# A change to a kernel

A Trainium2 kernel in Tile. Each change is traced through the code before it is run; then its result is given, and at the end why.

## The inputs

From the reference program:

~~~python
D_MODEL = 1024
BATCH = 1
SEQ = 1024
DEPTH = 1
SSM_D_INNER = D_MODEL
SSM_HEAD_DIM = 64
SSM_HEADS = SSM_D_INNER // SSM_HEAD_DIM
SSM_GROUPS = 4
SSM_D_STATE = 128
SSM_CONV = 4
SSM_CHUNK = 128
SSM_CONV_DIM = SSM_D_INNER + 2 * SSM_GROUPS * SSM_D_STATE
SB_HEAD_DIM = 128
SB_HEADS = 4
SB_QBLK = 128
NSA_HEAD_DIM = 64
NSA_Q_HEADS = 8
NSA_KV_HEADS = 2
CMP_STRIDE = 16
CMP_LEN = 2 * CMP_STRIDE
SEL_BLOCK = 64
N_SEL = 8
WINDOW = 512
NSA_QBLK = 32
D_FF = 11 * D_MODEL // 4
FFN_CONV = 3
NORM_EPS = 1e-6
NEG = -1e30
BIG = 1e30
IN_SPLIT_SIZES = (SSM_D_INNER, SSM_CONV_DIM, SSM_HEADS, 3 * SB_HEADS * SB_HEAD_DIM,
                  NSA_Q_HEADS * NSA_HEAD_DIM, 6 * NSA_KV_HEADS * NSA_HEAD_DIM, 3 * NSA_Q_HEADS, 3 * D_MODEL)
D_IN = sum(IN_SPLIT_SIZES)
kernel_name = "hybrid_ssd_stickbreak_nsa_block"
~~~

The reference program's inputs, by name, type and shape:

~~~text
x: float32 [1, 1024, 1024]
pre_mix_norm: float32 [1, 1024]
w_in: float32 [1, 1024, 9000]
ssm_conv_w: float32 [1, 4, 2048]
ssm_conv_b: float32 [1, 2048]
ssm_dt_bias: float32 [1, 16]
ssm_a_log: float32 [1, 16]
ssm_d: float32 [1, 16]
ssm_norm: float32 [1, 1024]
cmp_pos_k: float32 [1, 32, 64]
cmp_w1_k: float32 [1, 2048, 64]
cmp_w2_k: float32 [1, 64, 64]
cmp_pos_v: float32 [1, 32, 64]
cmp_w1_v: float32 [1, 2048, 64]
cmp_w2_v: float32 [1, 64, 64]
w_br_ssm: float32 [1, 1024, 1024]
w_br_sb: float32 [1, 512, 1024]
w_br_nsa: float32 [1, 512, 1024]
w_out: float32 [1, 1024, 1024]
post_mix_norm: float32 [1, 1024]
pre_ffn_norm: float32 [1, 1024]
ffn_w_up: float32 [1, 1024, 5632]
ffn_conv_w: float32 [1, 3, 5632]
ffn_conv_b: float32 [1, 5632]
ffn_w_down: float32 [1, 2816, 1024]
post_ffn_norm: float32 [1, 1024]
~~~

## The kernel

This version passes the check below. Parts that the changes do not touch are left out, as marked.

~~~python
import itertools
from contextlib import ExitStack
import numpy as np
import concourse.bass as bass
import concourse.tile as tile
from concourse import mybir
from concourse._compat import with_exitstack
F32 = mybir.dt.float32
R32 = mybir.dt.float32r
BF = mybir.dt.bfloat16
AF = mybir.ActivationFunctionType
OP = mybir.AluOpType
AX = mybir.AxisListType.X
PSUM = bass.MemoryType.PSUM
DRAM = bass.MemoryType.DRAM
T = 1024
DM = 1024
EPS = 1e-6
NEG = -1e30
# ... lines 20 to 22 left out
PV_PRE, PV_FFN, PV_SSM, PV_D, PV_CW, PV_CB, PV_FW, PV_FB, PV_PM, PV_PF = np.cumsum(
    [0, 8, 8, 8, 8, 64, 16, 132, 44, 8]).tolist()
PV_N = PV_PF + 8
C_ID, C_TI, C_MD, C_ME, C_TS, C_NT, C_NO = [128 * i for i in range(7)]
C_N = 7 * 128
def consts():
# ... lines 29 to 42 left out
    aug = np.zeros((2, 64, T), f)
# ... lines 44 to 64 left out
    add = np.where(valid, np.where(forced, f(1e30), f(0)), f(NEG)).astype(f)
# ... lines 66 to 69 left out
def layout(a):
# ... lines 71 to 92 left out
    wfm = units(w, np.concatenate(cols))
# ... lines 94 to 110 left out
    up = g["ffn_w_up"]
    dn = g["ffn_w_down"]
    dns = [units(dn[c * 128:(c + n) * 128], ar(DM)) for c, n in DOWN]
    out.update(
        xT=np.ascontiguousarray(x.T), wfm=wfm, pv=np.ascontiguousarray(pv),
        hv=np.ascontiguousarray(np.stack([g["ssm_dt_bias"], g["ssm_a_log"]])),
        pos=np.ascontiguousarray(np.tile(np.stack([g["cmp_pos_k"], g["cmp_pos_v"]]).transpose(2, 0, 1), (2, 1, 1))
                                 .reshape(128, 64)),
        w1=np.ascontiguousarray(np.stack([g["cmp_w1_k"], g["cmp_w1_v"]]).reshape(2, 32, 64, 64)
                                .transpose(0, 2, 1, 3)),
        w2=np.ascontiguousarray(np.stack([g["cmp_w2_k"], g["cmp_w2_v"]])),
        wb_ssm=units(g["w_br_ssm"], ar(DM)), wb_sb=units(g["w_br_sb"], ar(DM)),
        wb_nsa=units(g["w_br_nsa"], ar(DM)), wo=units(g["w_out"], ar(DM)),
# ... lines 124 to 141 stand in the diff
    dram = ctx.enter_context(tc.tile_pool(name="scratch", reuse_waits="tile", bufs=1, space=DRAM))
    wp = ctx.enter_context(tc.tile_pool(name="w", reuse_waits="tile", bufs=1))
    TABLE = "natural_log_exp_and_others"
    nc.scalar.preload_act_table_set(TABLE)
    tab = cp.tile([128, C_N], F32, name="tab")
    pv = cp.tile([128, PV_N], F32, name="pv")
    ones = cp.tile([128, 128], F32, name="ones")
    V.memset(ones, 1.0)
    ident = tab[:, C_ID:C_ID + 128]
    tri_i = tab[:, C_TI:C_TI + 128]
    rtab = cp.tile([128, 384], R32, name="rtab")
    tri_s_r, neg_tri_r, neg_one_r = [rtab[:, 128 * i:128 * (i + 1)] for i in range(3)]
    def rsqrt_mean(r, v, ps, n):
        V.tensor_scalar(v, ps, 1.0 / n, EPS, op0=OP.mult, op1=OP.add)
        act(r, v, AF.Ln)
        act(r, r, AF.Exp, scale=-0.5)
        V.tensor_tensor(v, v, r, op=OP.mult)
        V.tensor_tensor(v, v, r, op=OP.mult)
        V.tensor_scalar(v, v, -0.5, 1.5, op0=OP.mult, op1=OP.add)
        V.tensor_tensor(r, r, v, op=OP.mult)
    def sigmoid(dst, src):
        act(dst, src, AF.Exp, scale=-1.0)
        act(dst, dst, AF.Ln, bias=1.0)
        act(dst, dst, AF.Exp, scale=-1.0)
    def pvc(base, i, n=1):
        return pv[:, base + i:base + i + n]
    scr = {}
    def scratch(name, shape):
        scr[name] = dram.tile(shape, F32, name=name, tag=name)
        return scr[name]
    y_d = scratch("y_d", [16 * 128, T])
    g_d = scratch("g_d", [24 * 128, T])
# ... lines 174 to 187 stand in the diff
        out = []
        for h in halves:
            ps = pool.tile([128, 512], F32, name="dense", tag="dense")
            for k in range(nk):
                s = slice(k * 128, (k + 1) * 128)
                for a, b in ((hi, 0), (hi, 1), (lo, 0)):
# ... lines 194 to 199 stand in the diff
        n = len(taps) - 1
        act(o[:, hs(h)], ps, AF.Identity, bias=bias, scale=taps[0])
        if h == 0:
            V.tensor_copy(halo[:, :n], ps[:, 512 - n:])
        for d in range(1, n + 1):
            V.scalar_tensor_tensor(o[:, h * 512 + d:(h + 1) * 512], ps[:, :512 - d], taps[d],
                                   o[:, h * 512 + d:(h + 1) * 512], op0=OP.mult, op1=OP.add)
            if h == 1:
                V.scalar_tensor_tensor(o[:, 512:512 + d], halo[:, n - d:n], taps[d], o[:, 512:512 + d],
                                       op0=OP.mult, op1=OP.add)
    st1 = ctx.enter_context(ExitStack())
    hp = st1.enter_context(tc.tile_pool(name="hT", reuse_waits="tile", bufs=1))
    h_hi = hp.tile([128, 8, T], R32, name="h_hi")
    h_lo = hp.tile([128, 8, T], R32, name="h_lo")
    psd = st1.enter_context(tc.tile_pool(name="psd", reuse_waits="tile", bufs=2, space=PSUM))
    psa = st1.enter_context(tc.tile_pool(name="psa", reuse_waits="tile", bufs=1, space=PSUM))
    def h_rhs(k, h):
        s = slice(h * 512, (h + 1) * 512)
        return h_hi[:, k, s], h_lo[:, k, s]
    PS_BUFS = dict(s=2, t=2, o=1, b=1)
    def ps_(tag, dt=F32):
        return psa.tile([128, 512], dt, name="ps_" + tag, tag=tag, bufs=PS_BUFS[tag])
    def ps_s():
        return ps_("s")
    def ps_t():
# ... lines 225 to 232 stand in the diff
    tmw = start.enter_context(tc.tile_pool(name="tm_w", side="right", reuse_waits="tile", bufs=1))
    n1 = ExitStack()
    n1p = n1.enter_context(tc.tile_pool(name="n1", side="right", reuse_waits="tile", bufs=1))
    def load_x(h):
        xs = []
        for k in range(8):
            x = n1p.tile([128, 512], F32, name=f"x{k}", bufs=2)
            nc.sync.dma_start(x, A["xT"][k * 128:(k + 1) * 128, hs(h)])
            xs.append(x)
        return xs
    def norm(h, xs):
        ps = psd.tile([128, 512], F32, name="dense", tag="dense")
        for k in range(8):
            sq = n1p.tile([128, 512], F32, name="sq", bufs=2)
# ... lines 247 to 255 left out
    def load_tm(ci):
        ws = []
        n = 2 * (TM_CHUNKS[ci][1] - TM_CHUNKS[ci][0])
        for p in range(4):
            raw = tmw.tile([128, 592], F32, name="traw", bufs=2)[:, :n]
            nc.sync.dma_start(raw, A[f"wtm{ci}"][p])
            hi = tmw.tile([128, 592], R32, name="thi", bufs=4)[:, :n]
            lo = tmw.tile([128, 592], R32, name="tlo", bufs=4)[:, :n]
# ... lines 264 to 268 left out
    nc.sync.dma_start(pv, A["pv"])
# ... lines 270 to 272 left out
    nc.sync.dma_start(tab, A["c_tab"])
    norm(1, xs[1])
    n1.close()
    V.tensor_copy(rtab, tab[:, C_TS:C_TS + 384])
    U_CMP, U_SB, U_SSM, U_GATE = 0, 2, 14, 38
    def unit_steps(u, evict):
        w = load_w(A["wfm"][u], 1024)
        for h in range(2):
# ... lines 281 to 286 stand in the diff
        def take(self, n):
            for _ in itertools.islice(self.g, n):
                pass
        def rest(self):
# ... lines 291 to 307 stand in the diff
    nsa_stage(nc, tc, nsa, locals(), start)
    nsa.close()
    sb = ExitStack()
    sb_stage(nc, tc, sb, locals())
    sb.close()
    ssd = ExitStack()
# ... lines 314 to 322 left out
def nsa_stage(nc, tc, es, env, start):
    E = L(env)
    A, act, V, P, mm, tr, fl = E.A, E.act, E.V, E.P, E.mm, E.tr, E.fl
    ident, ps_s, ps_t, ps_o, ps_b, ps_tb = E.ident, E.ps_s, E.ps_t, E.ps_o, E.ps_b, E.ps_tb
    kp = es.enter_context(tc.tile_pool(name="nsa_k", reuse_waits="tile", bufs=1))
    qtm = kp.tile([128, 8, 512], F32, name="qtm")
    V1 = kp.tile([128, 8, 2, 2, 65], F32, name="V1")
    sg = kp.tile([128, 8, 24], F32, name="sg")
    KC = [kp.tile([128, 128], F32, name=f"KC{g}") for g in range(2)]
    VC = [kp.tile([128, 128], F32, name=f"VC{g}") for g in range(2)]
# ... lines 333 to 346 left out
    wk = early.enter_context(tc.tile_pool(name="nsa_w", side="right", reuse_waits="tile", bufs=1))
# ... lines 348 to 351 left out
    def token_major(ci, ws):
        n = TM_CHUNKS[ci][1] - TM_CHUNKS[ci][0]
        for t in range(8):
            ps = (ps_s, ps_t)[t % 2]() if ci == 0 else ps_s()
            for k in range(8):
                hi, lo = ws[k // 2]
# ... lines 358 to 375 left out
    for s in range(2):
# ... lines 377 to 388 left out
        def evict(h, ps):
            for b in range(2):
                V.tensor_tensor(kk[b][:, :, h * 32:(h + 1) * 32], ps.rearrange("p (c l) -> p l c", l=16),
                                pos[:, s, b * 16:(b + 1) * 16, None].to_broadcast([128, 16, 32]), op=OP.add)
        for _ in E.unit_steps(E.U_CMP + s, evict):
# ... lines 394 to 401 left out
        pt = ps_b()
# ... lines 403 to 407 left out
        for g in range(2):
            dst = (KC if s == 0 else VC)[g]
# ... lines 410 to 424 left out
    kg = es.enter_context(tc.tile_pool(name="nsa_kg", reuse_waits="tile", bufs=1))
    K1s = [[kg.tile([128, T], R32, name=f"K1_{g}_{a}") for a in range(2)] for g in range(2)]
    K2s = [[kg.tile([128, T], R32, name=f"K2_{g}_{a}") for a in range(2)] for g in range(2)]
# ... lines 428 to 432 left out
    def keys(g):
        K1, K2 = K1s[g], K2s[g]
# ... lines 435 to 453 left out
    nc.sync.dma_start(hv, bass.AP(tensor=A["hv"].tensor, offset=A["hv"].offset, ap=[[0, 128], [16, 2], [1, 16]]))
    dz = wk.tile([128, 8, 16], F32, name="dz")
    V.tensor_tensor(dz, dtr[:, :, 0:16], hv[:, 0:1, :].to_broadcast([128, 8, 16]), op=OP.add)
    da = wk.tile([128, 8, 16], F32, name="da")
    act(da, dz, AF.Abs)
    act(da, da, AF.Exp, scale=-1.0)
    act(da, da, AF.Ln, bias=1.0)
# ... lines 461 to 473 stand in the diff
    start.close()
    wk = es.enter_context(tc.tile_pool(name="nsa_q", reuse_waits="tile", bufs=2))
    def compressed(g, i):
        qs = qtm[:, i, g * 256:(g + 1) * 256]
        pq = ps_b()
        for a in range(2):
# ... lines 480 to 485 stand in the diff
        bias = wk.tile([128, 256], F32, name="cbias")
        nc.sync.dma_start(bias, A["c_bias"][g * 8 + i])
        p = wk.tile([128, 4, 64], F32, name="cp")
        pf = p.rearrange("p h n -> p (h n)")
        V.tensor_tensor(pf, ps, bias, op=OP.add)
        m4 = wk.tile([128, 8], F32, name="m4")
        V.tensor_reduce(m4[:, :4], p, axis=AX, op=OP.max)
        V.tensor_tensor(p, p, m4[:, :4, None].to_broadcast([128, 4, 64]), op=OP.subtract)
        act(pf, pf, AF.Exp)
        V.tensor_reduce(m4[:, 4:8], p, axis=AX, op=OP.add)
        V.reciprocal(m4[:, 4:8], m4[:, 4:8])
        V.tensor_tensor(p, p, m4[:, 4:8, None].to_broadcast([128, 4, 64]), op=OP.mult)
        if i == 0:
            V.tensor_scalar(pf, pf, some, None, op0=OP.mult)
        aug = wk.tile([128, 4, 32], BF, name="aug", bufs=3)
        P.memset(aug, 0.0)
        P.tensor_copy(aug[:, :, 0:3], qa[:, i, g * 4:(g + 1) * 4, :])
        if i >= 4:
            imp = wk.tile([128, 64], F32, name="imp")
            V.tensor_reduce(imp, p.rearrange("p h n -> p n h"), axis=AX, op=OP.add)
            im = wk.tile([128, 16], F32, name="im")
            iv = imp.rearrange("p (b r) -> p b r", r=4)
            V.tensor_reduce(im, iv, axis=AX, op=OP.add)
            V.tensor_tensor(im[:, 0:15], im[:, 0:15], iv[:, 1:16, 0], op=OP.add)
            V.tensor_tensor(im, im, fa[:, i, 0, :], op=OP.mult)
            V.tensor_tensor(im, im, fa[:, i, 1, :], op=OP.add)
            top = wk.tile([128, 8], F32, name="top")
            V.max(top, im)
            left = wk.tile([128, 16], F32, name="left")
# ... lines 515 to 536 stand in the diff
            tr(p1[:, h * 128:(h + 1) * 128], qd[:, h].rearrange("p a d -> p (a d)"), ident)
# ... lines 538 to 553 stand in the diff
                parts = [(lo, hi)] if hi - lo <= 512 else [(lo, lo + (hi - lo) // 256 * 128),
                                                          (lo + (hi - lo) // 256 * 128, hi)]
                for n, (c0, c1) in enumerate(parts):
                    pm = ps_t()
                    w = c1 - c0
                    edge = a == 1 and i >= 4 and c0 == lo
                    last = c1 == hi
                    mm(pm[:, :w], Q1[0:96, h * 128:(h + 1) * 128], K1[a][0:96, c0:c1], start=True,
                       stop=not (edge or last))
                    if edge:
                        mm(pm[:, 0:128], ident_b, mask_e, start=False, stop=not last)
# ... lines 565 to 570 stand in the diff
        MM = wk.tile([128, 4, 32], BF, name="MM")
        P.memset(MM, 0.0)
# ... lines 573 to 594 stand in the diff
                                channel_multiplier=-1)
            elif a == 1 and kb == i - 4:
# ... lines 597 to 660 stand in the diff
    A, act, V, P, mm, tr, fl = E.A, E.act, E.V, E.P, E.mm, E.tr, E.fl
    ident, ps_s, ps_t, ps_o, ps_b = E.ident, E.ps_s, E.ps_t, E.ps_o, E.ps_b
    hd = es.enter_context(tc.tile_pool(name="sb_h", reuse_waits="tile", bufs=2))
    wk = es.enter_context(tc.tile_pool(name="sb_w", reuse_waits="tile", bufs=2))
    def project(h, res):
        q_hi = hd.tile([128, T], R32, name="q_hi")
        q_lo = hd.tile([128, T], R32, name="q_lo")
        k_hi = hd.tile([128, T], R32, name="k_hi")
        k_lo = hd.tile([128, T], R32, name="k_lo")
        v = hd.tile([128, 8, 128], F32, name="v")
        res.extend((q_hi, q_lo, k_hi, k_lo, v))
        def ev_q(c, ps):
            s = E.hs(c)
# ... lines 674 to 679 left out
        def ev_v(c, ps):
            vT = hd.tile([128, 512], F32, name="vT")
            act(vT, ps, AF.Copy)
            pt = E.psd.tile([128, 512], F32, name="dense", tag="dense")
# ... lines 684 to 689 left out
    def chain(h, c, ps_z, ps_out, q_hi, q_lo, k_hi, k_lo, v):
        def tl(nm, dt=F32, bufs=None):
            return wk.tile([128, 512], dt, name=nm, tag=f"{nm}{c}", bufs=bufs)
        po = ps_out()
# ... lines 694 to 696 left out
        for kb in range(top, -1, -1):
            j = kb - 4 * c
            c0 = min(max(j, 0) * 128, 256)
            qs = slice(c * 512 + c0, (c + 1) * 512)
            ks = slice(kb * 128, (kb + 1) * 128)
            dg = slice(c0, (j + 1) * 128)
            def strict(x):
                if j >= 0:
                    P.affine_select(x[:, dg], x[:, dg], pattern=[[1, (j + 1) * 128 - c0]], compare_op=OP.is_ge,
                                    fill=0.0, base=c0 - 128 * j - 1, channel_multiplier=-1)
            pz = ps_z()
# ... lines 708 to 721 left out
            for n, (l, r) in enumerate(terms):
                mm(pz[:, c0:], l, r[:, c0:], start=False, stop=n == len(terms) - 1, skip_group_check=True)
            if kb > 0:
                if kb == top:
                    P.memset(R[:, :c0], 0.0)
                    P.tensor_copy(R[:, c0:], a[:, c0:])
                else:
                    P.tensor_tensor(R[:, c0:], R[:, c0:], a[:, c0:], op=OP.add)
                Rs = (tl("r_hi", R32), tl("r_lo", R32))
                act(Rs[0], R, AF.Copy)
                V.tensor_tensor(Rs[1], R, fl(Rs[0]), op=OP.subtract)
            yield
            act(a[:, c0:], pz[:, c0:], AF.Exp)
# ... lines 735 to 741 stand in the diff
        gens = [chain(h, 1, ps_s, ps_o, *qkv), chain(h, 0, ps_t, ps_b, *qkv)]
        n = m = 0
        while gens:
            for x in list(gens):
                if len(gens) == 2 and x is gens[1] and n % 2:
                    continue
                if next(x, 0) == 0:
                    gens.remove(x)
                m += 1
                if m % SB_FILL == 0:
                    fill.take(1)
            n += 1
    st = [[] for _ in range(4)]
    E.Fill(project(0, st[0])).rest()
    g0, g1 = N_GATES
    cut = [g0 + (g1 - g0) * n // 4 for n in range(5)]
    for h in range(4):
        more = [project(h + 1, st[h + 1])] if h < 3 else []
        fill = E.Fill(*more, E.gates(cut[h], cut[h + 1]))
        attend(h, fill, *st[h])
        fill.rest()
def ssd_stage(nc, tc, es, env):
    E = L(env)
    A, act, V, P, mm, tr, fl = E.A, E.act, E.V, E.P, E.mm, E.tr, E.fl
    ident, ps_s, ps_t, ps_o, ps_b, pvc = E.ident, E.ps_s, E.ps_t, E.ps_o, E.ps_b, E.pvc
# ... lines 767 to 772 stand in the diff
    def project(q, res):
        for u in range(6):
            o = gi.tile([128, T], F32, name=f"ssm{u}")
            res.append(o)
            if u < 4:
                cu = q * 4 + u
                halo = wk.tile([128, 4], F32, name="halo")
            def evict(h, ps):
                x = o[:, E.hs(h)]
                if u < 4:
                    E.conv(o, h, ps, [pvc(PV_CW, 4 * cu + 3 - d) for d in range(4)], pvc(PV_CB, cu), halo)
                tmp = wk.tile([128, 512], F32, name="ssm_t")
                silu(x, x if u < 4 else ps, tmp)
            yield from E.unit_steps(E.U_SSM + 6 * q + u, evict)
    def scan(q, fill, x0, x1, B, C, z0, z1):
# ... lines 788 to 790 left out
        hs = slice(4 * q, 4 * q + 4)
        tb = tri_i[:, None, :].to_broadcast([128, 4, 128])
        def front(c):
# ... lines 794 to 801 left out
            pt = ps_t()
# ... lines 803 to 809 left out
            cb = wk.tile([128, 128], F32, name="cb")
            V.tensor_tensor(cb, pt[:, 384:512], tri_i, op=OP.mult)
            W = wk.tile([128, 4, 128], F32, name="W")
# ... lines 813 to 820 left out
        def back(c, cs, xdt, W, Bt, xe):
# ... lines 822 to 827 left out
            if c < 7:
                pst = pb[:, 256:512]
                mm(pst, Bt, xe.rearrange("p h d -> p (h d)"), start=True, stop=True)
                if c == 0:
                    V.tensor_copy(sf, pst)
                else:
                    V.tensor_tensor(state, state, E.eend[:, c, hs, None].to_broadcast([128, 4, 64]), op=OP.mult)
                    V.tensor_tensor(sf, sf, pst, op=OP.add)
            po = ps_o()
            for h in range(4):
                o = po[(h % 2) * 64:(h % 2 + 1) * 64, (h // 2) * 128:(h // 2 + 1) * 128]
                mm(o, xdt[:, h, :], W[:, h, :], start=h < 2, stop=c == 0, skip_group_check=True)
            if c > 0:
# ... lines 841 to 847 stand in the diff
        st = front(0)
# ... lines 849 to 855 stand in the diff
            act(zs[n], xs[n], AF.Square)
        P.tensor_tensor(z0, z0, z1, op=OP.add)
        for h in range(2):
            s = slice(h * 512, (h + 1) * 512)
            ps = ps_s()
            mm(ps, E.ones, z0[:, s], start=True, stop=True)
            E.rsqrt_mean(z1[:, s], z0[:, s], ps, 256)
        for n in range(2):
            V.scalar_tensor_tensor(xs[n], xs[n], pvc(PV_SSM, 2 * q + n), z1, op0=OP.mult, op1=OP.mult)
            r0 = (2 * q + n) * 128
            nc.sync.dma_start(E.y_d[r0:r0 + 128, :], xs[n])
# ... lines 867 to 878 stand in the diff
    load_w, fm_unit = E.load_w, E.fm_unit
# ... lines 880 to 887 stand in the diff
    hs = E.hs
    br = ExitStack()
    yp = br.enter_context(tc.tile_pool(name="y", reuse_waits="tile", bufs=9))
    bt = br.enter_context(tc.tile_pool(name="br", reuse_waits="tile", bufs=2))
    def load_y(k):
        raw = bt.tile([128, T], F32, name="yraw")
        nc.sync.dma_start(raw, E.y_d[k * 128:(k + 1) * 128, :])
        hi = yp.tile([128, T], R32, name="yhi")
        lo = yp.tile([128, T], R32, name="ylo")
        act(hi, raw, AF.Copy)
        V.tensor_tensor(lo, raw, fl(hi), op=OP.subtract)
        return hi, lo
    part = {}
    for n, (br_i, k0, nk, src) in enumerate(((2, 12, 4, "wb_nsa"), (1, 8, 4, "wb_sb"), (0, 0, 8, "wb_ssm"))):
        ys = [load_y(k0 + k) for k in range(nk)]
        for j in range(8):
            pss = fm_unit(psd, load_w(A[src][j], nk * 128), lambda k, h: [y[:, hs(h)] for y in ys[k]], nk)
            e = bt.tile([128, T], F32, name="ge")
            nc.sync.dma_start(e, E.g_d[(br_i * 8 + j) * 128:(br_i * 8 + j + 1) * 128, :])
            for h in range(2):
# ... lines 908 to 914 left out
                elif n == 2:
                    P.tensor_tensor(b, part[h, j], b, op=OP.add)
                    hi, lo = mix[h, j] = hi_t(), lo_t()
                    act(hi, b, AF.Copy)
                    V.tensor_tensor(lo, b, fl(hi), op=OP.subtract)
    br.close()
    op = ExitStack()
    ow = op.enter_context(tc.tile_pool(name="ow", reuse_waits="tile", bufs=2))
    for h in range(2):
        o = ow.tile([128, 8, 512], F32, name="o")
        ss = ow.tile([128, 512], F32, name="oss")
        def sumsq(j, src):
            if j == 0:
                act(ss, src, AF.Square)
# ... lines 929 to 935 stand in the diff
            r = ow.tile([128, 512], F32, name="orstd")
            E.rsqrt_mean(r, ss, ps, DM)
            return r
        for j in range(8):
            ps, = fm_unit(psd, load_w(A["wo"][j], 1024), lambda k, _: mix[h, k], 8, halves=(h,))
            act(o[:, j, :], ps, AF.Copy)
# ... lines 942 to 1000 stand in the diff
            for k in range(nf):
                for n, (a, b) in enumerate(((hi, 0), (hi, 1), (lo, 0))):
                    mm(ps[:, :W], a[:, k * 128:(k + 1) * 128], ms[k][b][:, s], start=k == 0 and n == 0,
# ... lines 1004 to 1024 stand in the diff
    arrays = layout(inputs)
    arrays.update(consts())
    nc = bacc.Bacc("TRN2", target_bir_lowering=False, num_devices=1)
# ... lines 1028 to 1034 stand in the diff
~~~

## The check

Each version is built for the chip and then run in the instruction-level simulator with its race detector on. The run must end, and the outputs must be finite and agree with the reference within bounds. A version can fail by a data race, a semaphore race, a deadlock, NaN or inf, wrong values, a read of memory that it has not written, or a refusal by the build. The simulator fills memory that was never written with NaN and refuses most reads of bytes that still belong to an earlier tile. Tile gives a tile its slot at its first write; tiles of one tag take their slots in the order in which the code first writes them, while other ready work may be reordered; a deadlock over slots is found when the kernel is built.

## Change 1, to the kernel above

~~~diff
--- before.py
+++ after.py
@@ -124,18 +124,28 @@
         wup=units(up, fch), **{f"wdn{i}": d for i, d in enumerate(dns)})
     return out
 TM_CHUNKS = [(0, 256), (256, 512), (512, 768), (768, 1064)]
-DOWN = [(0, 4), (4, 4), (8, 4), (12, 4), (16, 4), (20, 2)]
-N_GATES = (12, 17)
-NSA_FILL = (2, 2, 2, 2, 2, 1, 1, 0)
+DOWN = [(0, 4), (4, 4), (8, 4), (12, 4), (16, 2), (18, 4)]
+LAST = [(0, 512), (512, 768), (768, 1024)]
+N_GATES = (9, 14)
+NSA_FILL = (2, 0)
+NSA_SLOTS = 9
+NSA_LAG = 2
 SB_FILL = 3
 SSD_FILL = 2
+SSD_LAST = 4
+SSD_GATES = 4
 @with_exitstack
 def trunk(ctx: ExitStack, tc: tile.TileContext, A: dict, outT: bass.AP, dbg=None):
     nc = tc.nc
     act = nc.scalar.activation
     V, P = nc.vector, nc.gpsimd
-    mm = nc.tensor.matmul
-    tr = nc.tensor.transpose
+    in_order = [False]
+    def pe(f):
+        def g(*a, **k):
+            i = f(*a, **k)
+            return tc.keep_in_program_order(i) if in_order[0] else i
+        return g
+    mm, tr = pe(nc.tensor.matmul), pe(nc.tensor.transpose)
     def fl(ap):
         return ap.bitcast(F32)
     cp = ctx.enter_context(tc.tile_pool(name="const", reuse_waits="tile", bufs=1))
@@ -174,14 +184,12 @@
     x1_d = scratch("x1_d", [DM, T])
     if dbg is not None:
         dbg.update(scr)
-    def load_w(src, n, bufs=2, pool=None, raws=2):
-        pool = pool or wp
-        raw = pool.tile([128, n], F32, name="wraw", bufs=raws)
+    def load_w(src, n, tiles=None):
+        raw = wp.tile([128, n], F32, name="wraw", bufs=2)
         nc.sync.dma_start(raw, src)
-        hi = pool.tile([128, n], R32, name="whi", bufs=bufs)
-        lo = pool.tile([128, n], R32, name="wlo", bufs=bufs)
+        hi, lo = tiles or (wp.tile([128, n], R32, name="whi", bufs=2), wp.tile([128, n], R32, name="wlo", bufs=2))
         act(hi, raw, AF.Copy)
-        P.tensor_tensor(lo, raw, fl(hi), op=OP.subtract)
+        (V if tiles else P).tensor_tensor(lo, raw, fl(hi), op=OP.subtract)
         return hi, lo
     def fm_unit(pool, w, rhs, nk, halves=(0, 1)):
         hi, lo = w
@@ -194,6 +202,15 @@
                     mm(ps, a[:, s], rhs(k, h)[b], start=k == 0 and a is hi and b == 0, stop=k == nk - 1 and a is lo)
             out.append(ps)
         return out
+    def half_unit(pool, w, rhs, nk, h, out):
+        ps = pool.tile([128, 512], F32, name="dense", tag="dense")
+        out.append(ps)
+        hi, lo = w
+        for k in range(nk):
+            s = slice(k * 128, (k + 1) * 128)
+            for a, b in ((hi, 0), (hi, 1), (lo, 0)):
+                mm(ps, a[:, s], rhs(k, h)[b], start=k == 0 and a is hi and b == 0, stop=k == nk - 1 and a is lo)
+            yield
     def hs(h):
         return slice(h * 512, (h + 1) * 512)
     def conv(o, h, ps, taps, bias, halo):
@@ -225,8 +242,8 @@
         return ps_("t")
     def ps_o():
         return ps_("o")
-    def ps_b():
-        return ps_("b")
+    def ps_b(dt=F32):
+        return ps_("b", dt)
     def ps_tb():
         return ps_("t", BF)
     start = ExitStack()
@@ -281,6 +298,12 @@
             ps, = fm_unit(psd, w, h_rhs, 8, halves=(h,))
             evict(h, ps)
             yield
+    def fine_steps(u, evict):
+        w = load_w(A["wfm"][u], 1024)
+        for h in range(2):
+            out = []
+            yield from half_unit(psd, w, h_rhs, 8, h, out)
+            evict(h, out[0])
     class Fill:
         def __init__(self, *gens):
             self.g = itertools.chain(*gens)
@@ -291,17 +314,18 @@
             for _ in self.g:
                 pass
     gp = st1.enter_context(tc.tile_pool(name="gp", reuse_waits="tile", bufs=2))
-    def gates(j0, j1):
+    def gates(j0, j1, steps=unit_steps):
         for j in range(j0, j1):
             def evict(h, ps):
                 e = gp.tile([128, 512], F32, name="gate_e")
                 sigmoid(e, ps)
                 nc.sync.dma_start(g_d[j * 128:(j + 1) * 128, hs(h)], e)
-            yield from unit_steps(U_GATE + j, evict)
+            yield from steps(U_GATE + j, evict)
     keep = st1.enter_context(tc.tile_pool(name="keep", reuse_waits="tile", bufs=1))
     dt_t = keep.tile([128, 8, 16], F32, name="dt_t")
     dta_hi = keep.tile([128, 8, 16], R32, name="dta_hi")
     dta_lo = keep.tile([128, 8, 16], R32, name="dta_lo")
+    dta = keep.tile([128, 8, 16], F32, name="dta")
     eac = keep.tile([128, 8, 16], F32, name="eac")
     eend = keep.tile([128, 8, 16], F32, name="eend")
     nsa = ExitStack()
@@ -461,13 +485,8 @@
     V.scalar_tensor_tensor(E.dt_t, dz, 0.0, da, op0=OP.max, op1=OP.add)
     ea = wk.tile([128, 16], F32, name="ea")
     act(ea, hv[:, 1, :], AF.Exp)
-    dta = wk.tile([128, 8, 16], F32, name="dta")
+    dta = E.dta
     V.scalar_tensor_tensor(dta, E.dt_t, -1.0, ea[:, None, :].to_broadcast([128, 8, 16]), op0=OP.mult, op1=OP.mult)
-    df = dta.rearrange("p c h -> p (c h)")
-    for lhs, dst in ((E.tri_i, E.eac), (E.ones, E.eend)):
-        ps = ps_b()
-        mm(ps[:, :128], lhs, df, start=True, stop=True)
-        act(dst.rearrange("p c h -> p (c h)"), ps[:, :128], AF.Exp)
     V.tensor_copy(E.dta_hi, dta)
     V.tensor_tensor(E.dta_lo, dta, fl(E.dta_hi), op=OP.subtract)
     early.close()
@@ -480,6 +499,7 @@
             tr(pq[:, a * 128:(a + 1) * 128], qs[:, a * 128:(a + 1) * 128], ident)
         qT = wk.tile([128, 2, 128], F32, name="qT", bufs=1)
         act(qT.rearrange("p a b -> p (a b)"), pq[:, :256], AF.Copy)
+        yield
         ps = pq[:, 256:]
         for a in range(2):
             mm(ps[:, a * 128:(a + 1) * 128], qT[:, a, :], KC[g], start=True, stop=True)
@@ -515,22 +535,24 @@
             V.match_replace(left, in_to_replace=top, in_values=im, imm_value=-3e38)
             V.tensor_tensor(left, left, im, op=OP.is_equal)
             V.tensor_scalar(aug[:, :, 3:19], left[:, None, :].to_broadcast([128, 4, 16]), NEG, None, op0=OP.mult)
+        for _ in range(3):
+            yield
         pt = ps_b()
         for a in range(2):
             tr(pt[:, a * 128:(a + 1) * 128], pf[:, a * 128:(a + 1) * 128], ident)
         pT = wk.tile([128, 2, 128], F32, name="pT", bufs=1)
         act(pT.rearrange("p a b -> p (a b)"), pt[:, :256], AF.Copy)
+        yield
         po = pt[:, 256:]
         for a in range(2):
             mm(po[:, a * 128:(a + 1) * 128], pT[:, a, :], VC[g], start=True, stop=True)
         y = wk.tile([128, 4, 64], F32, name="yacc", bufs=4)
         V.tensor_tensor(y, po.rearrange("p (h d) -> p h d", h=4),
                         sg[:, i, g * 4:(g + 1) * 4, None].to_broadcast([128, 4, 64]), op=OP.mult)
-        return g, i, qs, aug, y
-    def operands(g, i, qs, aug, y):
+        yield
         Q1 = wk.tile([128, 512], R32, name="Q1", bufs=3)
         Q2 = wk.tile([128, 512], R32, name="Q2", bufs=3)
-        p1 = ps_t()
+        p1 = ps_b()
         qd = wk.tile([128, 4, 2, 64], F32, name="qd", tag="qd", bufs=1)
         V.tensor_copy(qd, qs.rearrange("p (h d) -> p h d", h=4)[:, :, None, :].to_broadcast([128, 4, 2, 64]))
         for h in range(4):
@@ -538,16 +560,20 @@
         act(Q2, p1, AF.Copy)
         act(Q1[0:64, :], p1[0:64], AF.Copy)
         V.tensor_tensor(Q2[64:128, :], p1[64:128], fl(Q2[64:128, :]), op=OP.subtract)
-        p2 = ps_tb()
+        yield
+        yield
+        p2 = ps_b(BF)
         for h in range(4):
             tr(p2[64:96, h * 128:(h + 1) * 128], aug[:, h, :], ident_b)
         V.tensor_copy(Q1[64:96, :], p2[64:96])
-        return g, i, Q1, Q2, y
-    def maxima(g, i, Q1, Q2, y):
+        res[g, i] = Q1, Q2, y
+    def maxima(g, i):
         K1 = K1s[g]
+        Q1 = res[g, i][0]
         k0s = (0, max(0, i - 4))
         mx = wk.tile([128, 4, 2, 2], F32, name="mx")
         P.memset(mx, -3e38)
+        count = 0
         for h in range(4):
             for a in range(2):
                 lo, hi = k0s[a] * 128, (i + 1) * 128
@@ -565,6 +591,9 @@
                     if last:
                         mm(pm[:, w - 128:w], ident_b, mask_d, start=False, stop=True)
                     V.tensor_reduce(mx[:, h, a, n:n + 1], pm[:, :w], axis=AX, op=OP.max)
+                    count += 1
+                    if count % 2 == 0:
+                        yield
         m = wk.tile([128, 4, 2], F32, name="m")
         V.tensor_reduce(m, mx, axis=AX, op=OP.max)
         V.tensor_scalar(m, m, -1.0, None, op0=OP.mult)
@@ -573,22 +602,20 @@
         mv = MM[:, :, 0:4].rearrange("p h (a s) -> p h a s", a=2)
         V.tensor_copy(mv[:, :, :, 0], m)
         V.tensor_tensor(mv[:, :, :, 1], m, mv[:, :, :, 0], op=OP.subtract)
+        yield
         p3 = ps_tb()
         for h in range(4):
             tr(p3[96:128, h * 128:(h + 1) * 128], MM[:, h, :], ident_b)
         V.tensor_copy(Q1[96:128, :], p3[96:128])
-        return g, i, Q1, Q2, y
-    anchor = [None]
-    def attend(g, i, Q1, Q2, y):
-        K1, K2 = K1s[g], K2s[g]
-        k0s = (0, max(0, i - 4))
-        todo = []
-        def score(a, kb):
+    def attend():
+        run = []
+        def score(g, i, a, kb):
+            Q1, Q2, _ = res[g, i]
             pz = ps_s()
             ks = slice(kb * 128, (kb + 1) * 128)
-            anchor[0] = mm(pz, K1[a][:, ks], Q1, start=True, stop=False)
-            mm(pz, K2[a][:, ks], Q2, start=False, stop=True)
-            w = wk.tile([128, 4, 128], F32, name="wT", bufs=3)
+            mm(pz, K1s[g][a][:, ks], Q1, start=True, stop=False)
+            mm(pz, K2s[g][a][:, ks], Q2, start=False, stop=True)
+            w = wk.tile([128, 4, 128], F32, name="wT", bufs=4)
             act(w.rearrange("p h q -> p (h q)"), pz, AF.Exp)
             if kb == i:
                 P.affine_select(w, w, pattern=[[0, 4], [1, 128]], compare_op=OP.is_ge, fill=0.0, base=0,
@@ -597,64 +624,80 @@
                 P.affine_select(w, w, pattern=[[0, 4], [-1, 128]], compare_op=OP.is_ge, fill=0.0, base=-1,
                                 channel_multiplier=1)
             return w
-        def value(a, kb, w):
-            if kb == k0s[a]:
-                po[a] = ps_o()
-            mm(po[a][:65], V1[:, kb, a, g, :], w.rearrange("p h q -> p (h q)"), start=(kb == k0s[a]),
-               stop=(kb == i))
+        def value(w, g, i, a, kb):
+            k0 = max(0, i - 4) if a else 0
+            if kb == k0:
+                po[0] = ps_o()
+            mm(po[0][:65], V1[:, kb, a, g, :], w.rearrange("p h q -> p (h q)"), start=(kb == k0), stop=(kb == i))
             if kb == i:
-                oT[a] = wk.tile([128, 512], F32, name="oT", bufs=2)
-                act(oT[a][:65], po[a][:65], AF.Copy)
-        def merge(a):
+                oT = wk.tile([128, 512], F32, name="oT", bufs=2)
+                act(oT[:65], po[0][:65], AF.Copy)
+                later.append((1, lambda: merge(oT, g, i, a)))
+        def merge(oT, g, i, a):
+            y = res[g, i][2]
             pb = ps_s()
             pbv = pb[:, :4 * 66].rearrange("p (h d) -> p h d", h=4)
             for h in range(4):
-                tr(pbv[:, h, 0:65], oT[a][:65, h * 128:(h + 1) * 128], ident[:65, :65])
+                tr(pbv[:, h, 0:65], oT[:65, h * 128:(h + 1) * 128], ident[:65, :65])
             f = wk.tile([128, 4], F32, name="of")
             V.reciprocal(f, pbv[:, :, 64])
             V.tensor_tensor(f, f, sg[:, i, (a + 1) * 8 + g * 4:(a + 1) * 8 + (g + 1) * 4], op=OP.mult)
             o = wk.tile([128, 4, 64], F32, name="ob")
             V.tensor_tensor(o, pbv[:, :, 0:64], f[:, :, None].to_broadcast([128, 4, 64]), op=OP.mult)
             V.tensor_tensor(y, y, o, op=OP.add)
-        po, oT = {}, {}
-        blocks = [(a, kb) for a in range(2) for kb in range(k0s[a], i + 1)]
-        n0 = i + 1
-        ws = []
-        for n, (a, kb) in enumerate(blocks):
-            ws.append(score(a, kb))
-            if n >= 1:
-                value(*blocks[n - 1], ws[n - 1])
-            if n == n0 + min(1, i):
-                merge(0)
-        value(*blocks[-1], ws[-1])
-        return g, i, y, lambda: merge(1)
-    def finish(g, i, y, merge):
-        merge()
-        pt = ps_s()
-        yf = y.rearrange("p h d -> p (h d)")
-        for a in range(2):
-            tr(pt[:, a * 128:(a + 1) * 128], yf[:, a * 128:(a + 1) * 128], ident)
-        yT = wk.tile([128, 2, 128], F32, name="yT", bufs=1)
-        act(yT.rearrange("p a b -> p (a b)"), pt[:, :256], AF.Copy)
-        r0 = (12 + 2 * g) * 128
-        nc.sync.dma_start(E.y_d[r0:r0 + 256, i * 128:(i + 1) * 128].rearrange("(a p) q -> p a q", p=128), yT)
+            if a == 1:
+                later.append((2, lambda: finish(g, i, y)))
+        def finish(g, i, y):
+            pt = ps_s()
+            yf = y.rearrange("p h d -> p (h d)")
+            for a in range(2):
+                tr(pt[:, a * 128:(a + 1) * 128], yf[:, a * 128:(a + 1) * 128], ident)
+            yT = wk.tile([128, 2, 128], F32, name="yT", bufs=1)
+            act(yT.rearrange("p a b -> p (a b)"), pt[:, :256], AF.Copy)
+            r0 = (12 + 2 * g) * 128
+            nc.sync.dma_start(E.y_d[r0:r0 + 256, i * 128:(i + 1) * 128].rearrange("(a p) q -> p a q", p=128), yT)
+        po, later, wait = [None], [], []
+        while True:
+            b = yield
+            now = [f for n, f in later if n == 0]
+            later[:] = [(n - 1, f) for n, f in later if n > 0]
+            wait.append(b and (score(*b), *b))
+            for f in now:
+                f()
+            b = yield
+            if len(wait) > NSA_LAG:
+                b = wait.pop(0)
+                if b:
+                    value(*b)
     order = [(g, i) for g in range(2) for i in range(8)]
-    fill = E.Fill(E.gates(0, N_GATES[0]))
-    ca, cb, cm = [], [], []
-    for n in range(-3, 16):
-        if n + 3 < 16:
-            ca.append(compressed(*order[n + 3]))
-        if 0 <= n + 2 < 16:
-            cb.append(operands(*ca.pop(0)))
-        if 0 <= n + 1 < 16:
-            cm.append(maxima(*cb.pop(0)))
-            if n == -1:
-                fill.take(4)
-        if n >= 0:
+    res = {}
+    fill = E.Fill(E.gates(0, N_GATES[0], E.fine_steps))
+    E.in_order[0] = True
+    att = attend()
+    next(att)
+    for n in range(-2, 17):
+        ga = compressed(*order[n + 2]) if 0 <= n + 2 < 16 else iter(())
+        gb = maxima(*order[n + 1]) if 0 <= n + 1 < 16 else iter(())
+        blocks = []
+        if 0 <= n < 16:
             g, i = order[n]
-            finish(*attend(*cm.pop(0)))
-            with tc.issue_after(anchor[0].ins):
-                fill.take(NSA_FILL[i])
+            blocks = [(g, i, a, kb) for a in range(2) for kb in range(max(0, i - 4) if a else 0, i + 1)]
+        slots = max(NSA_SLOTS, len(blocks)) if n < 16 else 6
+        blocks = [None] * (slots - len(blocks)) + blocks
+        for b in blocks:
+            att.send(b)
+            idle = next(ga, 0) == 0
+            idle = next(gb, 0) == 0 and idle
+            fill.take(NSA_FILL[0] if b is None else NSA_FILL[1] + idle)
+            next(att)
+        for _ in itertools.chain(ga, gb):
+            pass
+    df = E.dta.rearrange("p c h -> p (c h)")
+    for lhs, dst in ((E.tri_i, E.eac), (E.ones, E.eend)):
+        ps = ps_b()
+        mm(ps[:, :128], lhs, df, start=True, stop=True)
+        act(dst.rearrange("p c h -> p (c h)"), ps[:, :128], AF.Exp)
+    E.in_order[0] = False
     fill.rest()
 def sb_stage(nc, tc, es, env):
     E = L(env)
@@ -735,7 +778,7 @@
             strict(a)
             mm(po[:, c0:], v[:, kb, :], a[:, c0:], start=kb == top, stop=kb == 0, skip_group_check=True)
             yield
-        y = wk.tile([128, 512], F32, name="ysb", bufs=1)
+        y = wk.tile([128, 512], F32, name="ysb", bufs=2)
         act(y, po, AF.Copy)
         nc.sync.dma_start(E.y_d[(8 + h) * 128:(9 + h) * 128, c * 512:(c + 1) * 512], y)
     def attend(h, fill, *qkv):
@@ -767,6 +810,7 @@
     gi = es.enter_context(tc.tile_pool(name="ssd_g", reuse_waits="tile", bufs=2))
     wk = es.enter_context(tc.tile_pool(name="ssd_w", reuse_waits="tile", bufs=2))
     tri_i = E.tri_i
+    last = [None]
     def silu(dst, src, tmp):
         E.sigmoid(tmp, src)
         V.tensor_tensor(dst, src, tmp, op=OP.mult)
@@ -841,7 +885,7 @@
                 yf = yi.rearrange("p h d -> p (h d)")
                 for n in range(2):
                     ns = slice(n * 128, (n + 1) * 128)
-                    mm(po[:, ns], yf[:, ns], ident, start=False, stop=True, skip_group_check=True)
+                    last[0] = mm(po[:, ns], yf[:, ns], ident, start=False, stop=True, skip_group_check=True)
             for n in range(2):
                 V.scalar_tensor_tensor(xs[n][:, cs], xs[n][:, cs], pvc(PV_D, 2 * q + n), po[:, n * 128:(n + 1) * 128],
                                        op0=OP.mult, op1=OP.add)
@@ -849,7 +893,7 @@
         for c in range(8):
             new = front(c + 1) if c < 7 else None
             back(*st)
-            fill.take(SSD_FILL)
+            fill.take(SSD_FILL if q < 3 else c < SSD_LAST)
             st = new
         for n in range(2):
             V.tensor_tensor(xs[n], xs[n], zs[n], op=OP.mult)
@@ -867,12 +911,13 @@
     st = [[] for _ in range(4)]
     E.Fill(project(0, st[0])).rest()
     g1 = N_GATES[1]
-    cut = [g1 + (24 - g1) * n // 4 for n in range(5)]
+    cut = [g1 + (24 - SSD_GATES - g1) * n // 3 for n in range(4)] + [24]
     for q in range(4):
         more = [project(q + 1, st[q + 1])] if q < 3 else []
         fill = E.Fill(*more, E.gates(cut[q], cut[q + 1]))
         scan(q, fill, *st[q])
-        fill.rest()
+        with tc.issue_after(last[0].ins):
+            fill.rest()
 def tail_stage(nc, tc, es, env):
     E = L(env)
     A, act, V, P, mm, tr, fl, pvc = E.A, E.act, E.V, E.P, E.mm, E.tr, E.fl, E.pvc
@@ -880,8 +925,8 @@
     psd = es.enter_context(tc.tile_pool(name="psd2", reuse_waits="tile", bufs=6, space=PSUM))
     psn = es.enter_context(tc.tile_pool(name="psn", reuse_waits="tile", bufs=2, space=PSUM))
     mp = es.enter_context(tc.tile_pool(name="mixed", reuse_waits="tile", bufs=1))
-    def hi_t():
-        return mp.tile([128, 512], R32, name="hi", bufs=16)
+    def hi_t(dt=R32):
+        return mp.tile([128, 512], dt, name="hi", bufs=16)
     def lo_t(dt=R32):
         return mp.tile([128, 512], dt, name="lo", bufs=17)
     mix, h2 = {}, {}
@@ -929,7 +974,7 @@
             else:
                 sq = ow.tile([128, 512], F32, name="osq")
                 act(sq, src, AF.Square)
-                P.tensor_tensor(ss, ss, sq, op=OP.add)
+                V.tensor_tensor(ss, ss, sq, op=OP.add)
         def rstd():
             ps = psn.tile([128, 512], F32, name="psn", tag="psn")
             mm(ps, E.ones, ss, start=True, stop=True)
@@ -942,59 +987,103 @@
             sumsq(j, ps)
         r = rstd()
         for j in range(8):
-            x = ow.tile([128, 512], F32, name="ox")
+            x = ow.tile([128, 512], F32, name="ox", bufs=8)
             nc.sync.dma_start(x, A["xT"][j * 128:(j + 1) * 128, hs(h)])
             V.scalar_tensor_tensor(o[:, j, :], o[:, j, :], pvc(PV_PM, j), r, op0=OP.mult, op1=OP.mult)
             V.tensor_tensor(o[:, j, :], o[:, j, :], x, op=OP.add)
             sumsq(j, o[:, j, :])
             nc.sync.dma_start(E.x1_d[j * 128:(j + 1) * 128, hs(h)], o[:, j, :])
         r = rstd()
-        for j in range(8):
-            V.scalar_tensor_tensor(o[:, j, :], o[:, j, :], pvc(PV_FFN, j), r, op0=OP.mult, op1=OP.mult)
-            hi, lo = h2[h, j] = hi_t(), lo_t()
-            act(hi, o[:, j, :], AF.Copy)
-            V.tensor_tensor(lo, o[:, j, :], fl(hi), op=OP.subtract)
+        for j in range(9):
+            if j < 8:
+                i = V.scalar_tensor_tensor(o[:, j, :], o[:, j, :], pvc(PV_FFN, j), r, op0=OP.mult, op1=OP.mult)
+                tc.keep_in_program_order(i)
+                hi, lo = h2[h, j] = hi_t(), lo_t()
+                act(hi, o[:, j, :], AF.Copy)
+            if j > 0:
+                hi, lo = h2[h, j - 1]
+                if j % 2:
+                    P.tensor_tensor(lo, o[:, j - 1, :], fl(hi), op=OP.subtract)
+                else:
+                    tc.keep_in_program_order(V.tensor_tensor(lo, o[:, j - 1, :], fl(hi), op=OP.subtract))
     op.close()
     fw = es.enter_context(tc.tile_pool(name="ffn", reuse_waits="tile", bufs=1))
     acc = fw.tile([128, 8, T], F32, name="acc")
     def h2_rhs(k, h):
         return h2[h, k]
-    def up(f, s):
-        u = 2 * f + s
-        pss = fm_unit(psd, load_w(A["wup"][u], 1024), h2_rhs, 8)
-        o = fw.tile([128, T], F32, name=f"u{s}", bufs=2 - s)
-        halo = fw.tile([128, 4], F32, name="halo", bufs=2)
-        for h, ps in enumerate(pss):
-            E.conv(o, h, ps, [pvc(PV_FW, 3 * u + 2 - d) for d in range(3)], pvc(PV_FB, u), halo)
-        return o
+    def up_tiles():
+        return [(fw.tile([128, T], F32, name=f"u{s}", bufs=2), fw.tile([128, 4], F32, name="halo", bufs=4))
+                for s in range(2)]
+    def up(f, tiles, halves=(0, 1)):
+        for s, (o, halo) in enumerate(tiles):
+            u = 2 * f + s
+            w = load_w(A["wup"][u], 1024)
+            for h in halves:
+                ps, = fm_unit(psd, w, h2_rhs, 8, halves=(h,))
+                E.conv(o, h, ps, [pvc(PV_FW, 3 * u + 2 - d) for d in range(3)], pvc(PV_FB, u), halo)
+            if s == 0 and halves[-1] == 1:
+                act(o, o, AF.Gelu_apprx_tanh)
+        if halves[-1] == 0:
+            return
+        a, b = tiles[0][0], tiles[1][0]
+        V.tensor_tensor(a, a, b, op=OP.mult)
+        hi = fw.tile([128, T], R32, name="mhi", bufs=6)
+        lo = fw.tile([128, T], R32, name="mlo", bufs=6)
+        act(hi, a, AF.Copy)
+        V.tensor_tensor(lo, a, fl(hi), op=OP.subtract)
+        ms.append((hi, lo))
+    def down(ci, ms, also=None):
+        nf = DOWN[ci][1]
+        for j in range(8):
+            pss = fm_unit(psd, load_w(A[f"wdn{ci}"][j], nf * 128), lambda k, h: [m[:, hs(h)] for m in ms[k]], nf)
+            for h, ps in enumerate(pss):
+                if ci == 0:
+                    act(acc[:, j, hs(h)], ps, AF.Copy)
+                else:
+                    V.tensor_tensor(acc[:, j, hs(h)], acc[:, j, hs(h)], ps, op=OP.add)
+            if also:
+                also(j)
+    todo = None
+    last = len(DOWN) - 1
+    first = [up_tiles() for _ in range(2)]
+    for f, tiles in enumerate(first):
+        up(f, tiles, (0,))
     for ci, (f0, nf) in enumerate(DOWN):
         ms = []
         for f in range(f0, f0 + nf):
-            a = up(f, 0)
-            act(a, a, AF.Gelu_apprx_tanh)
-            b = up(f, 1)
-            V.tensor_tensor(a, a, b, op=OP.mult)
-            hi = fw.tile([128, T], R32, name="mhi", bufs=5)
-            lo = fw.tile([128, T], R32, name="mlo", bufs=5)
-            act(hi, a, AF.Copy)
-            V.tensor_tensor(lo, a, fl(hi), op=OP.subtract)
-            ms.append((hi, lo))
-        last = ci == len(DOWN) - 1
+            if f < len(first):
+                up(f, first[f], (1,))
+            else:
+                up(f, up_tiles())
+        if ci < last - 1:
+            down(ci, ms)
+        elif ci < last:
+            todo = ms
+    tc.keep_in_program_order(nc.scalar.preload_act_table_set(E.TABLE))
+    ws, x1s = [], []
+    down(last - 1, todo, lambda j: ws.append(load_w(A[f"wdn{last}"][j], 512, (hi_t(), lo_t()))))
+    for j in range(8):
+        x1s.append((hi_t(F32), lo_t(F32)))
+        for h in range(2):
+            nc.sync.dma_start(x1s[j][h], E.x1_d[j * 128:(j + 1) * 128, hs(h)])
+    nf = DOWN[last][1]
+    ended = None
+    def start_norm(s, ss):
+        W = s.stop - s.start
+        ps = psn.tile([128, 512], F32, name="psn", tag="psn")
+        mm(ps[:, :W], E.ones, ss[:, :W], start=True, stop=True)
+        r = fw.tile([128, T], F32, name="u1", bufs=2)
+        E.rsqrt_mean(r[:, :W], ss[:, :W], ps[:, :W], DM)
         for j in range(8):
-            if not last:
-                pss = fm_unit(psd, load_w(A[f"wdn{ci}"][j], nf * 128), lambda k, h: [m[:, hs(h)] for m in ms[k]], nf)
-                for h, ps in enumerate(pss):
-                    if ci == 0:
-                        act(acc[:, j, hs(h)], ps, AF.Copy)
-                    else:
-                        V.tensor_tensor(acc[:, j, hs(h)], acc[:, j, hs(h)], ps, op=OP.add)
-    tc.keep_in_program_order(nc.scalar.preload_act_table_set(E.TABLE))
-    NP = 4
-    W = T // NP
-    ws = [load_w(A[f"wdn{ci}"][j], nf * 128, bufs=8, pool=fw) for j in range(8)]
-    for q in range(NP):
-        s = slice(q * W, (q + 1) * W)
-        ss = fw.tile([128, W], F32, name="fss", bufs=2)
+            V.tensor_tensor(acc[:, j, s], acc[:, j, s], r[:, :W], op=OP.mult)
+            h = s.start // 512
+            x1 = x1s[j][h][:, s.start - h * 512:s.stop - h * 512]
+            (V if s.stop == T and j % 2 else P).tensor_tensor(x1, x1, acc[:, j, s], op=OP.add)
+            nc.sync.dma_start(E.outT[j * 128:(j + 1) * 128, s], x1)
+    for s0, s1 in LAST:
+        s = slice(s0, s1)
+        W = s1 - s0
+        ss = fw.tile([128, T], F32, name="u0", bufs=2)
         for j in range(8):
             ps = psd.tile([128, 512], F32, name="dense", tag="dense")
             hi, lo = ws[j]
@@ -1004,21 +1093,17 @@
                        stop=k == nf - 1 and n == 2)
             V.tensor_tensor(acc[:, j, s], acc[:, j, s], ps[:, :W], op=OP.add)
             if j == 0:
-                act(ss, acc[:, j, s], AF.Square)
+                act(ss[:, :W], acc[:, j, s], AF.Square)
             else:
-                sq = fw.tile([128, W], F32, name="fsq", bufs=2)
-                act(sq, acc[:, j, s], AF.Square)
-                P.tensor_tensor(ss, ss, sq, op=OP.add)
-        ps = psn.tile([128, 512], F32, name="psn", tag="psn")
-        mm(ps[:, :W], E.ones, ss, start=True, stop=True)
-        r = fw.tile([128, W], F32, name="frstd", bufs=2)
-        E.rsqrt_mean(r, ss, ps[:, :W], DM)
-        for j in range(8):
-            V.scalar_tensor_tensor(acc[:, j, s], acc[:, j, s], pvc(PV_PF, j), r, op0=OP.mult, op1=OP.mult)
-            x1 = fw.tile([128, W], F32, name="fx1", bufs=2)
-            nc.sync.dma_start(x1, E.x1_d[j * 128:(j + 1) * 128, s])
-            V.tensor_tensor(x1, x1, acc[:, j, s], op=OP.add)
-            nc.sync.dma_start(E.outT[j * 128:(j + 1) * 128, s], x1)
+                sq = fw.tile([128, 512], F32, name="fsq", bufs=2)
+                act(sq[:, :W], acc[:, j, s], AF.Square)
+                V.tensor_tensor(ss[:, :W], ss[:, :W], sq[:, :W], op=OP.add)
+            act(acc[:, j, s], acc[:, j, s], AF.Copy, scale=pvc(PV_PF, j))
+            if j == 3 and ended:
+                start_norm(*ended)
+                ended = None
+        ended = s, ss
+    start_norm(*ended)
 def kernel(**inputs):
     import concourse.bacc as bacc
     from concourse.bass_utils import run_bass_kernel_spmd
@@ -1028,7 +1113,7 @@
     A = {k: nc.dram_tensor("in_" + k, v.shape, mybir.dt.from_np(v.dtype), kind="ExternalInput").ap()
          for k, v in arrays.items()}
     outT = nc.dram_tensor("out_0_dram", (DM, T), F32, kind="ExternalOutput").ap()
-    with tile.TileContext(nc) as tc:
+    with tile.TileContext(nc, schedule_with_timeline_sim=True) as tc:
         trunk(tc, A, outT)
     r = run_bass_kernel_spmd(nc, [{"in_" + k: v for k, v in arrays.items()}], core_ids=[0])
     return np.ascontiguousarray(r.results[0]["out_0_dram"].T)[None]
~~~

### Trace

1. The diff, in order.
- Constants: `DOWN` ends `(16, 2), (18, 4)`, and `LAST`, `NSA_SLOTS`, `NSA_LAG` and the new fill counts appear.
- `mm` and `tr` are wrapped by `pe`, which can keep program order.
- `load_w` takes ready tiles; `half_unit` and `fine_steps` yield per k on the `dense` PSUM tag.
- `ps_b(dt)`; `gates` takes a step function; `dta` moves to pool `keep`.
- NSA: `compressed` absorbs `operands`, `maxima` yields, `attend` becomes a coroutine with `wait` and `later`, and the driver loop is rewritten. The `eac`/`eend` matmuls move after that loop.
- SB: `ysb` gets bufs 2. SSD: `last[0]` and `issue_after`, new `cut`.
- Tail: `hi_t(dt)`, `ox` bufs 8, interleaved lo computation, first halves of two up units early, delayed `down`, tiles `u0`/`u1` reused as `ss` and `r`, three column parts in `LAST`.
- The context is built with `schedule_with_timeline_sim=True`.

2. `load_w` and `half_unit`. `hi, lo = tiles or (...)` makes two R32 tiles; the V or P subtraction reads SBUF only, so both engines are legal. `half_unit` starts at k 0, (hi, b 0) and stops at k 7, a lo. Its bank is held across yields; the printed NSA stage takes `dense` only through the fill, and there are two buffers. `evict` runs after the generator ends, when `out[0]` is complete. Closed.

3. `dta`. Who writes it before the moved matmuls? `V.scalar_tensor_tensor(dta, ...)` writes the `keep` tile under `dta = E.dta`, and `dta` was created before `nsa_stage` received `locals()`. The moved code then writes `eac` and `eend` before the SSD stage. Closed.

4. PSUM tag `b`, one buffer. In `compressed` the order is `pq`, `pt`, `p1`, `p2`. Each is last read (for example `act(qT...)`, then the `ps` addition for `pq`) before the next is first written, and only this generator uses the tag inside the loop. A BF tile of 512 columns is 1 KiB, within one bank, and the transposes write the dtype of `aug`. Order and size fit.

5. Generator alignment. `compressed` yields 1 + 3 + 1 + 1 + 2 = 8 times, so it has nine segments, within `NSA_SLOTS = 9`; any rest is drained by `itertools.chain(ga, gb)`. `res[g, i]` is set at the end of iteration n for order[n+2]; `maxima` reads it in iteration n+1 and `score` in n+2. For n = -2 only order[0] is compressed; for n = -1 its maxima are taken; for n = 0 it is scored. Definitions precede reads.

6. Slot counts. Tag `wT` has 4 buffers: `wait` holds at most three entries before the pop, so three are live. `oT` has 2: for i = 0, a = 0 is written in slot t, a = 1 in t+1, and merge a = 0 is traced in the first half of t+2. `yacc` has 4: y for order[n+2] is first written in segment 5 while n-1, n and n+1 can be live; four in all. `Q1` for n+2 is written in segment 6 and replaces n-1, whose last score was in iteration n-1. These counts hold.

7. The coroutine handshake. `next(att)` stops at the first `b = yield`; `att.send(b)` runs the due functions and stops at the second; `next(att)` runs `value` and returns to the first. `wait` grows to 3 in the third slot and pops one each slot, so a block appended in slot t reaches `value` in slot t+2.

8. Does everything in `later` run before the loop ends? Middle trip: n = 3, last block in its last slot, call that -1. `value` runs in slot 1 of n = 4 and appends `(1, merge)`. Slot 2: count 1 is not 0, becomes 0. Slot 3: merge runs and appends `(2, finish)`. Slot 4: 2 becomes 1. Slot 5: 1 becomes 0. Slot 6: finish runs. Nine slots exist, so finish is emitted.

9. Last trip. n = 15 is (g 1, i 7): 8 + 5 = 13 blocks, 13 slots, the last block in the last slot since Nones are put in front. n = 16 follows with `slots = ... if n < 16 else 6`, thus slots 0 to 5. By step 8: `value` in slot 1, merge in slot 3, finish at count 0 after slot 5, needing a slot 6. `range(-2, 17)` ends at 16 and nothing resumes `att` afterwards; the printed code that follows does only `df`, `eac`, `eend` and `fill.rest()`. So `finish(1, 7, y)` is never traced.

10. Consequence. `finish` holds the only NSA DMA into `y_d`: `r0 = (12 + 2 * g) * 128 = 1792`, rows 1792 to 2047, columns 896 to 1023. SB writes rows `(8 + h) * 128`, 1024 to 1535; SSD rows `(2 * q + n) * 128`, 0 to 1023. No printed line writes those 256 by 128 elements. The tail does read them: `load_y(12 + k)` for k 2 and 3 loads whole rows of `y_d` into `yraw`, then `act(hi, raw, AF.Copy)`. Never-written DRAM holds NaN.

11. Remaining places, briefly. `first` tiles are written in creation order u0, halo, u1, halo. `mhi` bufs 6 covers 2 held plus 4 new. `up` with halves `(0,)` returns before `ms`. `x1s` and `ws` reuse `hi`/`lo` slots after the last up unit has read `h2`. The SBUF left by `wraw`/`whi`/`wlo` in `ffn` exceeds what u1 and mhi/mlo add. No earlier build refusal appears.

12. Weighing. The fault of step 9 is fixed by counts and holds on every schedule; the other suspicions closed. The forecast is that the tail's load of `y_d` rows 1792 to 2047 takes bytes that were never written, with NaN as the result of that same read.

Verdict before the run: it reads memory that it has not written, or goes out of bounds (chance of passing: 5 in 100).

### Result

The version produced NaN or inf.

~~~text
NonfiniteError: y_d_69 has 16384 nan elements, 12.5%
~~~

## Trying a fix

Step 9 found it: `finish(1, 7, y)` needs a slot 6 that `else 6` never gives. In `y_d_69`, likely one 128 by 1024 `load_y` read, the 16384 NaN elements are 128 rows by columns 896 to 1023, 12.5%. The last trip must supply seven slots.

~~~diff
--- before.py
+++ after.py
@@ -683,5 +683,5 @@
             g, i = order[n]
             blocks = [(g, i, a, kb) for a in range(2) for kb in range(max(0, i - 4) if a else 0, i + 1)]
-        slots = max(NSA_SLOTS, len(blocks)) if n < 16 else 6
+        slots = max(NSA_SLOTS, len(blocks)) if n < 16 else 7
         blocks = [None] * (slots - len(blocks)) + blocks
         for b in blocks:
~~~

With slots 0 to 6 in the trip n = 16, the last send runs `finish(1, 7, y)`, so rows 1792 to 2047 get columns 896 to 1023 and `later` ends empty. The added slot also takes two fill steps, harmless even at exhaustion, and no tile tag gains a live tile. The remaining risk is a fault hidden in the tail; its slot order for `hi`, `lo`, `u0` and `u1` and its column slices recount well, so passing is likely. Chance of passing: 90 in 100.

The patched version passed the check.

The run confirms that a seventh slot in the last trip lets the version pass; it was not run on a chip. The patch cures the fault, since it traces a copy that was missing, and it keeps the whole change. The sentence before the run that the added slot takes two fill steps is false. The slot calls `fill.take(2)`, but the fill is empty by then: it yields 9 * 16 = 144 times, 136 of these are taken before the trip n = 16, and that trip's slots 0 to 4 run it to its end. The printed code shows no second place to mend. The 7 is `NSA_LAG + 5` for the present lag of 2, so a larger lag would need it raised.

## Why change 1 failed

The deciding rule is that a deferred call runs only if a later `send` reaches it; it comes from the code of `attend`. Before the change the driver called `finish(*attend(*cm.pop(0)))` within each trip, so the last block's merge and copy were traced at once and needed no later trip. On a chip the tail would likewise read those rows for tokens 896 to 1023 without this kernel having written them; what they would hold there was not run.

The trace in hindsight. The forecast was right in the mechanism and in the NaN of step 12; the verdict line names the class of an unwritten read, and the run reported it as NaN or inf. Steps 9 and 10 decided it, and the passing run of the patched version bears them out.

Step 2 is false in "takes `dense` only through the fill": `E.unit_steps(E.U_CMP + s, evict)` in the same stage takes `dense` through `fm_unit(psd, ...)`, before the fill is made.

Step 8 is false in "Nine slots exist": n = 4 has 5 + 5 = 10 blocks, so 10 slots. Neither alters the finding.

Step 11's space remark gave no sum; the patched version, which differs by one line, builds.

To carry over. When a change defers work through a countdown queue advanced by loop slots, run the last item through the drain iteration slot by slot and check that each call it appends is reached. Then check that every column of every row a later stage loads has a traced write.
